# A change to a kernel

A Trainium2 kernel in raw Bass. Each change is traced through the code before it is run; then its result is given, and at the end why.

## The inputs

From the reference program:

~~~python
D_MODEL = 1024
BATCH = 1
SEQ = 256
DEPTH = 2
DEC_BATCH = 8
DEC_SEQ = 4
PAST_LEN = 1024
PAGE_SIZE = 128
N_EVEN = (DEPTH + 1) // 2
N_ODD = DEPTH // 2
D_FF = 2816
EPS = 1e-6
H_A = 8
DH_A = 64
H_IDX = 16
D_IDX = 64
TOPK_MAX = 256
IDX_Q_BLOCK = 64
H_B = 8
DH_B = 64
R_DECAY = 64
R_AAA = 64
R_GATE = 128
D_B_IN = 3 * H_B * DH_B + R_DECAY + R_AAA + R_GATE
LNX_EPS = 64e-5
H_C = 4
DK_C = 64
DV_C = 128
ROPE_BASE = 10000.0
H_D = 4
DK_D = 64
DV_D = 128
CONV_W = 4
CHUNK = 64
D_AB_IN = 3 * H_A * DH_A + H_IDX * D_IDX + D_IDX + H_IDX + D_B_IN
D_AB_OUT = H_A * DH_A + H_B * DH_B
D_CD_IN = 2 * H_C * DK_C + 2 * H_C * DV_C + 2 * H_D * DK_D + 2 * H_D * DV_D + 2 * H_D
D_CD_OUT = H_C * DV_C + H_D * DV_D
kernel_name = 'hybrid_dsa_rwkv7_retnet_mlstm_step'
F32 = jnp.float32
~~~

The reference program's inputs, by name, type and shape:

~~~text
x_prompt: float32 [1, 256, 1024]
x_sample: float32 [8, 4, 1024]
cache_k: float32 [1, 80, 128, 8, 64]
cache_v: float32 [1, 80, 128, 8, 64]
cache_kidx: float32 [1, 80, 128, 64]
state_rwkv: float32 [1, 8, 8, 64, 64]
state_shift: float32 [1, 8, 1792]
state_ret: float32 [1, 8, 4, 64, 128]
state_mlstm_C: float32 [1, 8, 4, 128, 64]
state_mlstm_n: float32 [1, 8, 4, 64]
state_mlstm_m: float32 [1, 8, 4]
state_conv: float32 [1, 8, 3, 512]
page_table: int32 [8, 8]
norm_g: float32 [2, 6, 1024]
ffn_wg: float32 [2, 2, 1024, 2816]
ffn_wu: float32 [2, 2, 1024, 2816]
ffn_wd: float32 [2, 2, 2816, 1024]
ab_w_in: float32 [1, 1024, 4432]
ab_w_out: float32 [1, 1024, 1024]
kidx_g: float32 [1, 64]
rwkv_mu: float32 [1, 1792]
rwkv_w0: float32 [1, 512]
rwkv_w2: float32 [1, 64, 512]
rwkv_a0: float32 [1, 512]
rwkv_a2: float32 [1, 64, 512]
rwkv_g2: float32 [1, 128, 512]
rwkv_kk: float32 [1, 512]
rwkv_ka: float32 [1, 512]
rwkv_rk: float32 [1, 8, 64]
rwkv_lnx_g: float32 [1, 512]
rwkv_lnx_b: float32 [1, 512]
cd_w_in: float32 [1, 1024, 3080]
cd_w_out: float32 [1, 1024, 1024]
ret_gn: float32 [1, 4, 128]
conv_w: float32 [1, 4, 512]
conv_b: float32 [1, 512]
mlstm_if_b: float32 [1, 2, 4]
mlstm_gn: float32 [1, 4, 128]
~~~

## The kernel

This version passes the check below. Parts that the changes do not touch are left out, as marked.

~~~python
from collections import namedtuple
from contextlib import ExitStack
import numpy as np
import concourse.bass as bass
from concourse import mybir
F32 = mybir.dt.float32
I32 = mybir.dt.int32
ALU = mybir.AluOpType
ACT = mybir.ActivationFunctionType
AX_X = mybir.AxisListType.X
P = 128
D_MODEL, D_FF = 1024, 2816
KT = D_MODEL // P
FT = D_FF // P
TP = 256
NB, TS = 8, 4
NS = NB * TS
NT = TP + NS
# ... lines 19 to 27 left out
        self.nc, self.ctx, self.ins, self.outs = nc, ctx, ins, outs
# ... lines 29 to 35 left out
        self.stores = 0
# ... lines 37 to 61 left out
        self.stored = sem("stored")
# ... lines 63 to 142 left out
def split_pair(c, dve, first, u, i=0):
# ... lines 144 to 189 left out
class Pre:
# ... lines 191 to 201 left out
    def act_sd(self, act, bank):
        c = self.c
        act.wait_ge(c.pre_sum, self.nth + 1)
        act.activation(self.sd[:, :], bank[:, 0:NT], ACT.Sqrt, scale=1.0 / D_MODEL,
                       bias=c.eps[:, 0:1]).then_inc(c.pre_sd, 1)
# ... lines 207 to 232 left out
class Tail:
# ... lines 234 to 264 left out
    def act(self, act, bank):
        c = self.c
        f2 = 1.0 / (self.factor * self.factor)
        act.wait_ge(c.post_sum, self.done + 1)
        act.activation(self.sd[:, :], bank[:, 0:QT], ACT.Sqrt, scale=f2 / D_MODEL,
                       bias=c.eps[:, 0:1] if f2 == 1 else c.eps[:, 1:2]).then_inc(c.post_sd, 1)
# ... lines 271 to 277 left out
    def dve(self, dve):
# ... lines 279 to 286 left out
        def scaled(n0, n1):
            r = c.banks[1][:, 0:NT].rearrange("p (a t) -> p a t", a=1).to_broadcast([P, n1 - n0, NT])
            c.links["dve"] += 1
            dve.tensor_tensor(self.t[:, n0:n1], self.yg[:, n0:n1], r, ALU.mult).then_inc(c.chain["dve"], 1)
# ... lines 291 to 378 left out
    first, first_down = c.pairs, c.downs
# ... lines 380 to 537 left out
        for half in range(2):
# ... lines 539 to 574 left out
def project_values(c, pe, pair, tile_done, tiles=(0, 1, 2), ks=range(KT)):
    pe.wait_ge(c.pair_split, pair + 2)
    for i in tiles:
        t0, n = TOK[i]
        for k in ks:
            cols = slice(t0, t0 + n)
# ... lines 581 to 590 left out
CH = 5
L = 64
NP_ = CH * L
# ... lines 594 to 601 stand in the diff
    S = {}
    for n in ("mix_loaded", "rows_loaded", "par_loaded", "state_loaded", "shift_ready", "mixed", "lora_in", "lora_sum", "lora_out", "ld_done", "w_done",
              "kk_sq", "kk_sum", "kk_max", "root_done", "inverse_done", "kk_all", "ar_done", "bk_done", "prod_done", "sv_done",
              "act_grp", "act_out", "dve_grp", "dve_out", "pw_sum", "pw_out", "pwt_sum", "pwt_out", "x_sum", "x_out",
              "rhs_sum", "rhs_out", "sa_sum", "sa_out", "y_sum", "y_out", "st_sum", "st_out",
              "i0_sum", "i0_out", "ub_done", "ss_sum", "ss_out", "mean_sum", "yc_done", "yc_sq", "var_all", "var_used", "ss_add", "zeroed"):
        S[n] = c.stage_sem(n + "_rk")
    mu = par[:, 0:14]
    w0, a0, kkw, ka, rk, lng, lnb, omka = (par[:, 14 + 4 * j:18 + 4 * j] for j in range(8))
    wa2 = idx.cmask[:, :, :].rearrange("p a n -> p (a n)")
    shiftT = idx.shared_cols[:, 0:14 * NB].rearrange("p (j b) -> p j b", b=NB)
    seg = c.rstd
# ... lines 614 to 621 stand in the diff
    AR = spare[:, 2 * HP * NP_:4 * HP * NP_].rearrange("p (a h n) -> p a h n", a=2, h=HP)
    BK = spare[:, 0:2 * HP * NP_].rearrange("p (h c a l) -> p h c a l", h=HP, c=CH, a=2)
    BKt = spare[:, 4 * HP * NP_:4 * HP * NP_ + CH * HP * P].rearrange("p (c h n) -> p c h n", c=CH, h=HP)
    G = c.down[:, :].rearrange("p s k m -> p (s k m)")[:, 0:CH * 2 * HP * P].rearrange("p (c q h n) -> p c q h n", c=CH, q=2, h=HP)
    MATS = CH * HP * L
# ... lines 627 to 633 stand in the diff
    pair_rows = spare[0:8, MATS:MATS + HP * P].rearrange("p (h n) -> p h n", h=HP)
    I0 = spare[:, MATS + HP * P:MATS + HP * P + 2 * HP * L].rearrange("p (h a n) -> p h a n", h=HP, a=2)[:, :, :, 0:NS]
    gmask = spare[:, 2048:2048 + 2 * P].rearrange("p (a n) -> p a n", a=2)
    av, Gt = ymix[:, 4:8], c.xscratch2[:, HP:2 * HP]
    spare = c.xscratch2[:, :].rearrange("p k t -> p (k t)")
    RHS, STt, RS = (spare[:, o:o + HP * L].rearrange("p (h l) -> p h l", h=HP) for o in (0, HP * L, 2 * HP * L))
    spare = pages[:, :].rearrange("p j n -> p (j n)")
    s0t = z[:, Z_R:Z_V].rearrange("p a t -> p (a t)")[:, 0:NB * HP * L].rearrange("p (b h l) -> p b h l", b=NB, h=HP)
# ... lines 642 to 648 stand in the diff
        return slice(q * 64, q * 64 + 64)
    def bc(ap, shape):
        return ap.to_broadcast(shape)
    def first_loads(pool):
        pool.wait_ge(A["wi_done"], 1)
        pool.wait_ge(A["ip_rel"], 16)
        for dst, src in ((par[:, 0:14 + 7 * HP], "rk_par"), (shiftT, "shiftT"), (seg[:, :], "seg"), (pair_cols, "pair_cols"), (bmask, "bmask"),
                         (id2, "id2"), (amask, "amask"), (gmask, "gmask")):
            pool.dma_start(dst, c.ins[src]).then_inc(S["mix_loaded"], 16)
    def lora_loads(pool):
        pool.wait_ge(A["mp_done"], 1)
        pool.dma_start(wa2, c.ins["wa2"]).then_inc(S["mix_loaded"], 16)
    def zeros(pool):
        pool.wait_ge(A["kv_used"], NB + 3)
        pool.memset(AR[:, :, :, NT:NP_], 0.0).then_inc(S["zeroed"], 1)
        pool.memset(BK[:, :, 4, :, NS:L], 0.0).then_inc(S["zeroed"], 1)
        pool.wait_ge(A["kv_used"], NB + 4)
        pool.memset(U[:, :, :, :, :], 0.0).then_inc(S["zeroed"], 1)
    def restricted_keys(pool):
        pool.wait_ge(S["x_out"], N_POWERS)
        for h in range(HP):
            pool.tensor_tensor(BKb[:, h], BKt[:, 4, h].rearrange("p (a n) -> p a n", a=1).to_broadcast([P, NB, P]),
                               bmask.rearrange("p (b a) -> p b a", a=1).to_broadcast([P, NB, P]), ALU.mult).then_inc(S["ub_done"], 1)
    def sample_decays(pool):
        for h in range(HP):
# ... lines 674 to 685 stand in the diff
        sp.wait_ge(S["shift_ready"], 1)
        sp.dma_start(c.outs["shift"], zlast[:, :, :]).then_inc(out.slot_free, 16)
        sp.wait_ge(S["dve_grp"], 15)
        send_pairs(c, sp, c.ins["w_ab_out"], 0, 1)
        sp.wait_ge(S["st_out"], 4)
        c.store(sp, c.outs["rwkv_p"], ST[:, 1])
        sp.wait_ge(S["y_sum"], 5)
        sp.wait_ge(S["ub_done"], HP)
# ... lines 694 to 715 stand in the diff
        ln(dve.tensor_scalar(e1, e1, -EXP_HALF, None, ALU.mult))
# ... lines 717 to 749 stand in the diff
    def chunks(dve, ln):
# ... lines 751 to 771 left out
        for it in range(1, 6):
# ... lines 773 to 796 left out
                dve.tensor_tensor(ST[:, 0], ps, wc, ALU.mult).then_inc(S["st_out"], 1)
# ... lines 798 to 800 left out
                dve.tensor_tensor(ST[:, c_ % 2], STt[:, :, :], wc, ALU.mult).then_inc(S["st_out"], 1)
# ... lines 802 to 841 left out
        dve.reciprocal(rows8, rows8).then_inc(S["inverse_done"], 1)
        sample_state(2)
        split_pair(c, dve, out.first, 1)
        for h in range(HP):
            dve.wait_ge(S["var_all"], h + 1)
            dve.tensor_tensor(f3[:, h], f3[:, h], B[2 + h % 2][:, 0:NT], ALU.mult).then_inc(S["var_used"], 1)
            dve.wait_ge(S["var_used"], h + 1)
            dve.tensor_tensor(ymix[:, 4 + h], f3[:, h], f1[:, h], ALU.add).then_inc(out.ymix_made, 1)
# ... lines 850 to 852 left out
        sample_state(3)
# ... lines 854 to 881 stand in the diff
            act.activation(Gt[:, h], free[h][:, 0:NT], ACT.Copy).then_inc(S["lora_out"], 1)
        act.wait_ge(S["zeroed"], 3)
# ... lines 884 to 897 left out
        for it in range(1, 6):
            src, dst = (it - 1) % 2, it % 2
# ... lines 900 to 934 left out
        for h in range(HP):
            act.wait_ge(S["yc_done"], h + 1)
            act.activation(f2[:, h], e2[:, h], ACT.Square).then_inc(S["yc_sq"], 1)
        act.wait_ge(S["i0_sum"], 2)
        act.activation(rows8, B[6][0:8, 0:NT], ACT.Sqrt, scale=1.0 / 64, bias=c.eps[0:8, 3:4]).then_inc(S["root_done"], 1)
        act.wait_ge(S["var_all"], HP)
        for h in range(HP):
            act.wait_ge(out.ymix_made, 2 + h)
# ... lines 943 to 952 stand in the diff
            mm = pe.matmul(B[1][0:8, 0:NT], pair_cols[:, h], f2[:, h], start=(h == 0), stop=(h == HP - 1))
        mm.then_inc(S["kk_sum"], 1)
# ... lines 955 to 974 stand in the diff
                pe.wait_ge(S["act_out"], c_ - 2)
# ... lines 976 to 981 left out
    def chunk_products(pe):
        pe.wait_ge(S["bk_done"], 1)
# ... lines 984 to 1022 left out
        for it in range(1, 6):
            src, dst = (it - 1) % 2, it % 2
# ... lines 1025 to 1148 left out
        def spread(h):
            if h >= 2:
                pe.wait_ge(S["var_used"], h - 1)
            pe.matmul(B[2 + h % 2][:, 0:NT], pair_rows[:, h], rows8, start=True, stop=True).then_inc(S["var_all"], 1)
# ... lines 1153 to 1161 left out
                out.product(pe, n, k_)
        for k_ in range(4, KT):
# ... lines 1164 to 1171 stand in the diff
N_POWERS = 1 + len(GROUPS[0]) + 4 * len(GROUPS[1])
NEG = -1.0e30
TAKEN = -3.0e38
KP = 64
KS = 256
# ... lines 1177 to 1183 stand in the diff
class IndexKeys:
    def __init__(self, c, ctx):
        self.table = c.sb("table", [1, NB * NPG], I32, ctx=ctx)
        self.keys = c.sb("index_keys", [P, NB, PAST], ctx=ctx)
        self.table_loaded, self.landed = c.stage_sem("table_loaded"), c.stage_sem("index_keys_landed")
        self.par_loaded = c.stage_sem("par_loaded_ds")
# ... lines 1190 to 1196 left out
        self.numbers = {}
    def read_numbers(self, sp, c, *sequences):
        for b in sequences:
            self.numbers[b] = [sp.value_load(self.table[0:1, bass.ds(b * NPG + j, 1)], min_val=0, max_val=c.n_pool - 1) for j in range(NPG)]
def dsa_stage(c, z, vtok, ymix, ymix_lo, idx, pre, joined):
    nc = c.nc
    npairs, stream, first = 16, c.ins["w_ab"], c.pairs
    assert first % RING == 2
    z_done, v_sum, rt_ready, v_done = (
        c.stage_sem(n + "_ab") for n in ("z_done", "v_sum", "rt_ready", "v_done"))
    c.limit = nc.sbuf_top
    S = {n: c.stage_sem(n + "_ds") for n in (
        "ki_sq", "ki_sum", "ki_sd", "ki_done", "wi_done", "qi_done", "qz_zero", "qz_done",
        "ip_sum", "ip_rel", "ip_acc", "is_sum", "is_rel", "is_used", "is_out",
        "tp_max", "tp_rep", "mp_done", "q_moved", "ts_max", "ts_rep", "ms_done",
        "sp_sum", "ri_done", "nb_done", "sp_exp", "pn_done", "pt_sum", "pt_out", "op_sum", "op_out",
        "ks_sum", "ks_out", "mb_sum", "mb_done", "ss_nb", "ss_exp", "ss_norm", "st_sum", "st_out", "pv_sum", "pv_out", "kv_used")}
    kv_landed = [c.stage_sem(f"kv_landed{i}") for i in range(6)]
    S["par_loaded"] = idx.par_loaded
    with ExitStack() as ctx:
# ... lines 1217 to 1224 left out
        shared = sb("shared", [P, 160 + 1536 + 16 + 2 * KEYS])
        early = ymix[:, 0:4].rearrange("p a t -> p (a t)")
# ... lines 1227 to 1229 left out
        qz = shared[:, 672:1696].rearrange("p (b h n) -> p b h n", b=NB, h=HP)
        iss, rank = (shared[0:NS, 1712 + i * KEYS:1712 + (i + 1) * KEYS] for i in range(2))
        zlast = sb("zlast", [P, 14, 1 + NB])
        spare = c.down[:, :].rearrange("p s k m -> p (s k m)")
# ... lines 1234 to 1257 left out
        rk = recurrence(c, z, ymix, ymix_lo, idx, S, par, zlast, shared, eight_pages, two_pages, joined)
        KEY_SLOTS = (0, 1, 2, 3, 0, 1, 2, 3)
        KEY_LOADS = (1, 1, 1, 1, 2, 2, 2, 2)
        VALUE_SLOTS = (4, 5, 0, 1, 2, 3, 4, 5)
        VALUE_LOADS = (1, 1, 3, 3, 3, 3, 2, 2)
# ... lines 1263 to 1268 left out
        B = c.banks
        q, k, qz_src, ki = z[:, 0:4], z[:, 4:8], z[:, 8:16], z[:, 30]
        def half(u):
            return slice(u * 64, u * 64 + 64)
# ... lines 1273 to 1287 stand in the diff
                             (idx.esel[:, :], "esel"), (idx.wmask[:, :, :], "wmask"), (idx.bsel[:, :, :], "bsel")):
                sp.dma_start(dst, c.ins[src]).then_inc(idx.par_loaded, 16)
            sp.wait_ge(idx.table_loaded, 16)
            idx.read_numbers(sp, c, 0, 1, 2, 3)
            sp.wait_ge(c.pair_done, first + npairs)
# ... lines 1293 to 1311 stand in the diff
                    load("cache_k", b, KEY_SLOTS[b], range(4 * u, 4 * u + 4))
            for u in range(2):
                sp.wait_ge(S["kv_used"], 6 + 2 * u)
# ... lines 1315 to 1318 left out
            sp.wait_ge(c.stored, 48)
# ... lines 1320 to 1324 left out
        def gpsimd(pool):
            pool.wait_ge(z_done, 1)
            pool.memset(qi[:, :, :, :, :], 0.0).then_inc(S["qz_zero"], 1)
            pool.wait_ge(c.pair_done, first + npairs + 2)
            pool.wait_ge(S["qz_zero"], 1)
            pool.memset(qz[:, :, :, :], 0.0).then_inc(S["qz_zero"], 1)
            rk.first_loads(pool)
            pool.wait_ge(S["is_out"], 2)
            for s in range(4):
# ... lines 1334 to 1339 stand in the diff
        def tensor(pe):
            def values_in(i, ks):
                project_values(c, pe, first + npairs, lambda i, mm: mm.then_inc(*((v_sum, 1) if i < 2 else (c.pair_done, 2))), (i,), ks)
            def index_scores(i):
                if i >= 2:
                    pe.wait_ge(S["ip_rel"], 2 * i - 2)
                for e in range(2):
                    for t in range(2):
                        p_ = (i + t) % 2
# ... lines 1349 to 1357 left out
            pe.wait_ge(S["par_loaded"], 112)
# ... lines 1359 to 1363 left out
            pe.wait_ge(S["wi_done"], 1)
            index_scores(0)
            for n in range(KT):
# ... lines 1367 to 1373 stand in the diff
            def weigh(n):
                g, ch = n // 3, n % 3
                c0, w = CHUNKS[ch]
# ... lines 1377 to 1381 left out
                else:
                    for s in range(4):
# ... lines 1384 to 1390 stand in the diff
                if ch == 0:
                    pe.wait_ge(idx.landed, 16 * NB * NPG)
                if n >= 3:
                    pe.wait_ge(S["is_rel"], n - 2)
                for e in range(2):
                    b = 2 * g + e
                    rhs = kix[:, b, c0:c0 + w] if ch < 2 else ki[:, TP:NT]
                    mm = pe.matmul(B[2 + n % 3][64 * e:64 * e + 64, 0:w], qi[:, b].rearrange("p a h t -> p (a h t)"), rhs, start=True, stop=True)
                mm.then_inc(S["is_sum"], 1)
# ... lines 1400 to 1406 stand in the diff
                    pe.wait_ge(S["pt_out"], h - 1)
# ... lines 1408 to 1411 left out
            def values(h):
                hp, p_ = h // 2, h % 2
# ... lines 1414 to 1459 left out
            pe.wait_ge(S["ms_done"], 1)
            pe.wait_ge(S["ks_out"], 6)
            for n in range(6):
                g, ch = n // 3, n % 3
                c0, w = CHUNKS[ch]
# ... lines 1465 to 1470 stand in the diff
                for m in range(3):
                    n = 3 * g + m
                    if n >= 3:
                        pe.wait_ge(S["st_out"], n - 2)
# ... lines 1475 to 1483 left out
            def sample_values(seqs, js):
                g = seqs[0] // 4
                for j in js:
                    for b in seqs:
                        cols = slice(32 * (b % 4), 32 * (b % 4) + 32)
                        if j < NPG:
                            mm = pe.matmul(B[5 + g][cols, :], pts[:, g, j, cols], page_of(VALUE_SLOTS[b], j), start=(j == 0), stop=False)
                        else:
                            mm = pe.matmul(B[5 + g][cols, :], pts[0:NS, g, 8, cols], vtok[0:NS, 2, :], start=False, stop=True)
                return mm
            def pages_landed(seqs):
                for b in seqs:
# ... lines 1496 to 1517 stand in the diff
            rk.chunk_products(pe)
# ... lines 1519 to 1523 left out
        def scalar(act):
            pre.act_sd(act, B[6])
            act.wait_ge(z_done, 1)
            act.dma_start(idx.table[:, :], c.ins["table"]).then_inc(idx.table_loaded, 16)
            act.wait_ge(idx.table_loaded, 16)
# ... lines 1529 to 1533 left out
            def value_rows(i):
                n = TOK[i][1]
                if i < 2:
                    act.wait_ge(v_sum, i + 2)
                else:
                    act.wait_ge(c.pair_done, first + npairs + 2)
                act.activation(vtok[0:n, i], B[4 + i][0:n, :], ACT.Copy, scale=rt[0:n, i:i + 1]).then_inc(v_done, 1)
# ... lines 1541 to 1547 left out
            act.activation(kisd[:, :], B[0][:, 0:NT], ACT.Sqrt, scale=1.0 / 64, bias=c.eps[:, 0:1]).then_inc(S["ki_sd"], 1)
            for n in range(16):
# ... lines 1550 to 1552 left out
                act.activation(rel4[:, n % 4], B[n % 4][:, :], ACT.Relu).then_inc(S["ip_rel"], 1)
# ... lines 1554 to 1560 stand in the diff
                act.wait_ge(S["is_sum"], n + 1)
# ... lines 1562 to 1567 stand in the diff
                    act.activation(sc[:, g, c0:c0 + w], B[5 + ch][:, 0:w], ACT.Copy).then_inc(S["ks_out"], 1)
# ... lines 1569 to 1584 left out
                    keys_out(0)
# ... lines 1586 to 1591 stand in the diff
            def weights_out(g):
                for m in range(3):
                    act.wait_ge(S["st_sum"], 3 * g + m + 1)
                    if m < 2:
                        act.activation(pts[:, g, 4 * m:4 * m + 4], B[m][:, :].rearrange("p (j r) -> p j r", j=4), ACT.Copy).then_inc(S["st_out"], 1)
                    else:
                        act.activation(pts[0:NS, g, 8], B[m][0:NS, 0:P], ACT.Copy).then_inc(S["st_out"], 1)
            def values_out(g):
# ... lines 1600 to 1608 stand in the diff
            rk.chunks_out(act)
        def vector(dve):
            def ln(ins):
                c.link(dve, "dve", ins)
            project_dve(c, dve, z, z_done, npairs, npairs + 2, first, pre)
            dve.wait_ge(S["par_loaded"], 112)
# ... lines 1615 to 1648 left out
                    dve.match_replace(out=work[:, t], in_to_replace=t8[:, t], in_values=work[:, t], imm_value=TAKEN).then_inc(S["tp_rep"], 1)
# ... lines 1650 to 1661 stand in the diff
                ln(dve.tensor_reduce(mx[:, bf], B[bf][:, :].rearrange("p (t n) -> p t n", t=2), AX_X, ALU.max))
                dve.tensor_scalar(nb_[:, bf], mx[:, bf], -SCALE_A, None, ALU.mult).then_inc(S["nb_done"], 1)
# ... lines 1664 to 1667 left out
            def out(hp):
                dve.wait_ge(S["op_sum"], 2 * hp + 2)
                dve.tensor_copy(ymix[:, hp, 0:TP], B[4][:, 0:TP]).then_inc(S["op_out"], 1)
            dve.wait_ge(S["is_used"], 12)
# ... lines 1672 to 1676 left out
            def top_eight(i):
                if i:
                    dve.wait_ge(S["ts_rep"], i)
                dve.max(sq[:, 8 * i:8 * i + 8], wq).then_inc(S["ts_max"], 1)
                if i < QW // 8 - 1:
                    dve.wait_ge(S["ts_max"], i + 1)
                    dve.match_replace(out=wq, in_to_replace=sq[:, 8 * i:8 * i + 8], in_values=wq, imm_value=TAKEN).then_inc(S["ts_rep"], 1)
            def merge_quarters():
# ... lines 1685 to 1691 left out
                while d >= 1:
                    av, bv = (x.rearrange("p (m e d) -> p m e d", e=2, d=d) for x in (a, b))
                    dve.tensor_tensor(bv[0:96, :, 0], av[0:96, :, 0], av[0:96, :, 1], ALU.max)
                    last = dve.tensor_tensor(bv[0:96, :, 1], av[0:96, :, 0], av[0:96, :, 1], ALU.min)
                    if d == 1:
                        last.then_inc(S["ts_max"], 1)
                    else:
# ... lines 1699 to 1705 stand in the diff
                ln(dve.scalar_tensor_tensor(pb_[quarter(0)], moved[quarter(0)], -1.0, pa_[quarter(0)], ALU.mult, ALU.max))
                ln(dve.tensor_reduce(kth[:, :], pb_[quarter(0)], AX_X, ALU.min))
# ... lines 1708 to 1720 stand in the diff
                    if i == ROUNDS[h] + 1:
                        norm(h)
                if ROUNDS[h] == ROUNDS[h + 1]:
# ... lines 1724 to 1730 left out
            def masked(g):
                for ch, (c0, w) in enumerate(CHUNKS):
                    n = 3 * g + ch
                    dve.wait_ge(S["ks_out"], n + 1)
                    dve.wait_ge(S["mb_sum"], n + 1)
                    dve.tensor_tensor(sc[:, g, c0:c0 + w], sc[:, g, c0:c0 + w], B[6 + n % 2][:, 0:w], ALU.add).then_inc(S["mb_done"], 1)
            def largest(g):
                dve.wait_ge(S["mb_done"], 3 * g + 3)
                ln(dve.tensor_reduce(mxs[:, g:g + 1], sc[:, g], AX_X, ALU.max))
                dve.tensor_scalar(nbs[:, g:g + 1], mxs[:, g:g + 1], -SCALE_A, None, ALU.mult).then_inc(S["ss_nb"], 1)
            def divided(g):
                dve.wait_ge(S["ss_exp"], g + 1)
# ... lines 1743 to 1752 stand in the diff
                dve.wait_ge(S["pv_sum"], g + 1)
                for h in range(8):
                    src = B[6 * g][half(h % 2), (h // 2) * P:(h // 2) * P + P].rearrange("p (b h t) -> p b h t", b=4, h=8)
                    last = dve.tensor_copy(ymix[half(h % 2), h // 2, TP + 16 * g:TP + 16 * g + 16].rearrange("p (b t) -> p b t", t=TS), src[:, :, h])
# ... lines 1757 to 1763 left out
class CdParams:
    def __init__(self, c, ctx):
        def sb(n, shape, src=None):
# ... lines 1767 to 1787 left out
    def load(self, c, eng):
        for t, src in self.loads:
            eng.dma_start(t[:], c.ins[src]).then_inc(self.loaded, 16)
def cd_stage(c, z, vtok, ymix, ymix_lo, params, pre, out):
    npairs, stream, first = 8, c.ins["w_cd"], c.pairs
    assert first % RING == 0
    z_done, v_sum, rt_sum, rt_ready, v_done, gates_raw = (
        c.sem(n + "_cd") for n in ("z_done", "v_sum", "rt_sum", "rt_ready", "v_done", "gates_raw"))
    GATES, VC, VD, OUT = npairs, npairs + 1, npairs + 3, npairs + 5
    ymix_made, ymix_high, ymix_split = out.ymix_made, out.ymix_high, out.ymix_split
    states_stored, wt_made = out.slot_free, c.sem("wt_made_cd")
    S = {n: c.sem(n + "_cm") for n in (
        "n_loaded", "rs_loaded", "c_loaded", "rot_sum", "rope_done", "qdec_done", "ext_pad", "conv_out", "conv_done", "silu_done",
        "gate_x", "gate_ln", "gate_arg", "gate_exp", "s_sum", "s_out", "kt_sum", "kt_out", "y_sum", "y_out", "rp_sum", "rp_out",
        "vb_done", "rn_sum", "rn_out", "gut_sum", "m_sum", "e_arg", "e_exp", "qk_sum", "a_done", "emj_sum", "emj_out", "sq_sum", "qsc_done",
        "wt_sum", "c_kept", "kd_sum", "kd_out", "num_sum", "h_done", "cp_sum", "cp_out", "kb_done", "cn_sum", "cn_out", "n_sum", "n_out",
        "mean_sum", "yc_done", "yc_sq", "var_sum", "var_sd", "var_rows", "var_all", "var_used", "gates_done", "padded")}
    with ExitStack() as ctx:
# ... lines 1806 to 1808 left out
        p_ = params
# ... lines 1810 to 1812 left out
        spare = c.ring[:, :].rearrange("p s a k m -> p (s a k m)")
        c0 = c.in_pair_hi("c0_cm", [P, NB, 4, 64], 0)[:, :, :, :]
# ... lines 1815 to 1851 left out
        B = c.banks
        vc, vd = vtok[:, 0:3], vtok[:, 3:6]
        Q, K, GC, OG = z[:, 0:2], z[:, 2:4], z[:, 4:8], z[:, 12:16]
        def half(u):
            return slice(u * 64, u * 64 + 64)
# ... lines 1857 to 1860 left out
        def sync(sp):
# ... lines 1862 to 1869 left out
            def out_pair(u):
                slot = (first + OUT + u) % RING
# ... lines 1872 to 1911 left out
            def ln(ins):
                c.link(dve, "dve", ins)
# ... lines 1914 to 2113 left out
        def scalar(act):
            def value_rows(w, i):
                n = TOK[i][1]
                if i < 2:
                    act.wait_ge(v_sum, 2 * w + i + 1)
                else:
                    act.wait_ge(c.pair_done, first + (VC, VD)[w] + 2)
                act.activation(vtok[0:n, 3 * w + i], B[4 + i][0:n, :], ACT.Copy, scale=rt[0:n, i:i + 1]).then_inc(v_done, 1)
# ... lines 2122 to 2394 left out
        self.c, self.name, self.first, self.ymix_lo, self.banks = c, name, first, ymix_lo, banks
# ... lines 2396 to 2416 left out
    first = c.pairs
# ... lines 2418 to 2537 left out
    cols = np.concatenate([q, k, qi, zb, ki, ki, wi, np.zeros((D_MODEL, 112), np.float32)], 1)
# ... lines 2539 to 2606 left out
    last = np.concatenate([TP - 1 - np.arange(TP), np.tile(TS - 1 - np.arange(TS), P // TS)]).reshape(3, P).T
# ... lines 2608 to 2636 left out
    pair = (np.arange(8)[:, None, None] == 2 * np.arange(4)[:, None] + q[None]).astype(np.float32)
# ... lines 2638 to 2676 left out
    ins = {name: nc.dram_tensor(f"in_{name}", a.shape, _mybir.dt.from_np(a.dtype), kind="ExternalInput").ap()
           for name, a in laid.items()}
# ... lines 2679 to 2683 left out
~~~

## The check

Each version is built for the chip and then run in the instruction-level simulator with its race detector on. The run must end, and the outputs must be finite and agree with the reference within bounds. A version can fail by a data race, a semaphore race, a deadlock, NaN or inf, wrong values, a read of memory that it has not written, or a refusal by the build. The simulator fills memory that was never written with NaN and refuses most reads of bytes that still belong to an earlier tile.

## Change 1, to the kernel above

~~~diff
--- before.py
+++ after.py
@@ -594,8 +594,9 @@
 HP = 4
 Z_R, Z_K, Z_V, Z_WA, Z_G = 16, 20, 24, 28, 29
 EXP_HALF = float(np.exp(-0.5))
+MIXED = 27
 Recurrence = namedtuple("Recurrence", (
-    "first_loads", "lora_loads", "zeros", "restricted_keys", "sample_decays", "rows_load", "last_loads", "stores", "inputs", "chunks", "lora_inputs", "lora_out", "decays", "chunks_out",
+    "first_loads", "lora_loads", "zeros", "restricted_keys", "sample_decays", "mixing", "last_tokens", "rates_taken", "rows_load", "last_loads", "stores", "inputs", "chunks", "decay_inputs", "lora_out", "decays", "chunks_out",
     "decay_products", "key_squares", "rate_products", "key_norms", "value_products", "chunk_products"))
 def recurrence(c, z, ymix, ymix_lo, idx, A, par, zlast, shared, pages, small, out):
     nc = c.nc
@@ -614,8 +615,9 @@
     spare = idx.wmask[:, :, :].rearrange("p a n -> p (a n)")
     pair_cols, bmask = spare[:, 0:8 * HP].rearrange("p (h n) -> p h n", h=HP), spare[:, 8 * HP:8 * HP + NB]
     id2, amask = z[:, 31, 0:L], z[:, 31, L:3 * L].rearrange("p (a n) -> p a n", a=2)
-    D, lw = z[:, 0:14], z[:, 14:16]
-    e1, e2, e3 = D[:, 0:4], D[:, 4:8], D[:, 8:12]
+    lw = z[:, 14:16]
+    e1, e2, e3 = z[:, 0:4], z[:, 4:8], z[:, 8:12]
+    decay_in, gate_in = z[0:64, Z_WA], z[:, Z_G]
     f1, f2, f3 = (shared[:, i * HP * NT:(i + 1) * HP * NT].rearrange("p (h t) -> p h t", h=HP) for i in range(3))
     rows8 = shared[0:8, 3 * HP * NT:3 * HP * NT + NT]
     spare = c.ring[:, :].rearrange("p s a k m -> p (s a k m)")
@@ -627,7 +629,7 @@
     spare = idx.keys[:, :].rearrange("p b n -> p (b n)")
     PW, PWT = ([spare[:, o:o + MATS].rearrange("p (m l) -> p m l", l=L) for o in os] for os in ((0, MATS), (2 * MATS, 3 * MATS)))
     U = spare[:, 4 * MATS:6 * MATS].rearrange("p (c q h l) -> p c q h l", c=CH, q=2, h=HP)
-    g2 = spare[:, 6 * MATS:6 * MATS + 512]
+    g2 = z[:, 12:14].rearrange("p a t -> p (a t)")[:, 0:512]
     BKb = spare[:, 0:HP * NB * P].rearrange("p (h b n) -> p h b n", h=HP, b=NB)
     spare = c.xscratch[:, :].rearrange("p k t -> p (k t)")
     X = spare[:, 0:MATS].rearrange("p (n l) -> p n l", l=L)
@@ -642,7 +644,7 @@
     AKV = spare[:, NB * HP * L:NB * HP * L + MATS].rearrange("p (c h l) -> p c h l", c=CH, h=HP)
     ST = small[:, 0:2 * HP * L].rearrange("p (a h l) -> p a h l", a=2, h=HP)
     B = c.banks
-    free = [B[2], B[3], B[4], B[7]]
+    free, early = [B[2], B[3], B[4], B[7]], [B[3], B[4], B[6], B[7]]
     r, k, v = z[:, Z_R:Z_R + 4], z[:, Z_K:Z_K + 4], z[:, Z_V:Z_V + 4]
     yT = f3
     def half(q):
@@ -674,12 +676,42 @@
             pool.wait_ge(S["ss_add"], h + 1)
             pool.tensor_tensor(s0t[:, :, h], s0t[:, :, h], bc(e1[:, h, TP + TS - 1:NT:TS].rearrange("p (b a) -> p b a", a=1), [P, NB, L]),
                                ALU.mult).then_inc(S["ss_out"], 1)
+    def mixing(pool):
+        pool.wait_ge(S["mix_loaded"], 16 * 9)
+        pool.wait_ge(S["shift_ready"], 1)
+        zz = z[:, 16:30]
+        n = 0
+        def step(out_, in0, in1, op):
+            nonlocal n
+            if n:
+                pool.wait_ge(S["mixed"], n)
+            pool.tensor_tensor(out_, in0, in1, op).then_inc(S["mixed"], 1)
+            n += 1
+        def rates(j0, j1, w):
+            return mu[:, j0:j1].rearrange("p (j a) -> p j a", a=1).to_broadcast([P, j1 - j0, w])
+        d = shared[:, 0:2 * (TP - 1)].rearrange("p (j t) -> p j t", j=2)
+        for j in range(0, 14, 2):
+            pair = zz[:, j:j + 2]
+            step(d, pair[:, :, 0:TP - 1], pair[:, :, 1:TP], ALU.subtract)
+            step(d, d, rates(j, j + 2, TP - 1), ALU.mult)
+            step(pair[:, :, 1:TP], pair[:, :, 1:TP], d, ALU.add)
+        first = shared[:, 0:14].rearrange("p (j a) -> p j a", a=1)
+        step(first, zz[:, :, 0:1], rates(0, 14, 1), ALU.mult)
+        step(zz[:, :, 0:1], zz[:, :, 0:1], first, ALU.subtract)
+        ds = shared[:, 0:14 * NS].rearrange("p (j n) -> p j n", j=14)
+        d4 = shared[:, 0:14 * NS].rearrange("p (j b t) -> p j b t", j=14, t=TS)
+        zs = zz[:, :, TP:NT].rearrange("p a (b t) -> p a b t", t=TS)
+        step(d4[:, :, :, 1:TS], zs[:, :, :, 0:TS - 1], zs[:, :, :, 1:TS], ALU.subtract)
+        step(d4[:, :, :, 0], shiftT[:, :, :], zs[:, :, :, 0], ALU.subtract)
+        step(ds, ds, rates(0, 14, NS), ALU.mult)
+        step(zz[:, :, TP:NT], zz[:, :, TP:NT], ds, ALU.add)
+        assert n == MIXED
     def rows_load(sp):
         sp.wait_ge(A["op_sum"], 8)
         sp.dma_start(pair_rows, c.ins["pair_rows"]).then_inc(S["rows_loaded"], 16)
+        sp.wait_ge(A["ms_done"], 1)
+        sp.dma_start(g2, c.ins["g2"]).then_inc(S["par_loaded"], 16)
     def last_loads(sp):
-        sp.wait_ge(A["kv_used"], NB + 4)
-        sp.dma_start(g2, c.ins["g2"]).then_inc(S["par_loaded"], 16)
         sp.wait_ge(S["prod_done"], HP)
         sp.dma_start(s0t, c.ins["s0t"]).then_inc(S["state_loaded"], 16)
     def stores(sp):
@@ -694,22 +726,14 @@
         send_pairs(c, sp, c.ins["w_ab_out"], 1, 3)
         sp.wait_ge(S["ss_out"], HP)
         c.store(sp, c.outs["rwkv_s"], s0t[:, :, :, :])
-    def inputs(dve, ln):
-        dve.wait_ge(S["mix_loaded"], 16 * 9)
-        dve.wait_ge(c.stored, 48)
+    def last_tokens(dve):
         zz = z[:, 16:30]
         dve.tensor_copy(zlast[:, :, 0:1], zz[:, :, TP - 1:TP])
-        ln(dve.tensor_copy(zlast[:, :, 1:1 + NB], zz[:, :, TP + TS - 1:NT:TS]))
-        dve.tensor_scalar(omka, ka, -1.0, 1.0, ALU.mult, ALU.add)
-        dve.tensor_tensor(D[:, :, 1:TP], zz[:, :, 0:TP - 1], zz[:, :, 1:TP], ALU.subtract).then_inc(S["shift_ready"], 1)
-        dve.tensor_scalar(D[:, :, 0:1], zz[:, :, 0:1], -1.0, None, ALU.mult)
-        Ds = D[:, :, TP:NT].rearrange("p a (b t) -> p a b t", t=TS)
-        zs = zz[:, :, TP:NT].rearrange("p a (b t) -> p a b t", t=TS)
-        dve.tensor_tensor(Ds[:, :, :, 1:TS], zs[:, :, :, 0:TS - 1], zs[:, :, :, 1:TS], ALU.subtract)
-        ln(dve.tensor_tensor(Ds[:, :, :, 0], shiftT[:, :, :], zs[:, :, :, 0], ALU.subtract))
-        for j in [12, 13, 4, 5, 6, 7, 0, 1, 2, 3, 8, 9, 10, 11]:
-            ins = dve.scalar_tensor_tensor(zz[:, j], D[:, j], mu[:, j:j + 1], zz[:, j], ALU.mult, ALU.add).then_inc(S["mixed"], 1)
-        dve.wait_ge(S["mixed"], 14)
+        dve.tensor_copy(zlast[:, :, 1:1 + NB], zz[:, :, TP + TS - 1:NT:TS]).then_inc(S["shift_ready"], 1)
+    def inputs(dve, ln):
+        dve.wait_ge(S["mixed"], MIXED)
+        dve.wait_ge(c.stored, 48)
+        ln(dve.tensor_scalar(omka, ka, -1.0, 1.0, ALU.mult, ALU.add))
         for h in range(HP):
             dve.tensor_scalar(f1[:, h], k[:, h], kkw[:, h:h + 1], None, ALU.mult).then_inc(S["kk_sq"], 1)
         dve.wait_ge(S["lora_out"], HP)
@@ -717,33 +741,35 @@
         for h in range(HP):
             last = dve.tensor_tensor_scan(e2[:, h], seg[:, :], e1[:, h], 0.0, ALU.mult, ALU.add)
         ln(last)
+        dve.tensor_tensor(e3, e2, e1, ALU.subtract).then_inc(S["kk_max"], 1)
+        dve.wait_ge(S["lora_out"], 2 * HP)
+        for h in range(HP):
+            last = dve.tensor_scalar(f3[:, h], av[:, h], ka[:, h:h + 1], omka[:, h:h + 1], ALU.mult, ALU.add)
+        ln(last)
+        ln(dve.tensor_tensor(k, k, f3[:, :, :], ALU.mult))
         dve.wait_ge(S["kk_sum"], 1)
         dve.tensor_scalar(rows8, B[1][0:8, 0:NT], 1e-24, None, ALU.max).then_inc(S["kk_max"], 1)
-        dve.tensor_tensor(e3, e2, e1, ALU.subtract).then_inc(S["kk_max"], 1)
+        def scaled(slot_of, a):
+            for q in range(2):
+                for c0, c1, n in ((0, 4, L), (4, 5, NS)):
+                    cols = slice(c0 * L, c0 * L + (c1 - c0) * n)
+                    last = dve.tensor_tensor(BK[half(q), :, c0:c1, slot_of(q), 0:n],
+                                             a[half(q), :, cols].rearrange("p h (c l) -> p h c l", l=n),
+                                             e2[half(q), :, cols].rearrange("p h (c l) -> p h c l", l=n), ALU.mult)
+            return last
+        dve.wait_ge(S["w_done"], 3)
+        dve.wait_ge(S["zeroed"], 2)
+        dve.tensor_tensor(AR[:, 1, :, 0:NT], r, e1, ALU.mult)
+        scaled(lambda q: 1 - q, k)
         dve.wait_ge(S["root_done"], 1)
         dve.reciprocal(rows8, rows8).then_inc(S["inverse_done"], 1)
         for h in range(HP):
             dve.wait_ge(S["kk_all"], h + 1)
             last = dve.tensor_tensor(f1[:, h], f1[:, h], free[h][:, 0:NT], ALU.mult)
         ln(last)
-        dve.wait_ge(S["lora_out"], 2 * HP)
-        dve.tensor_tensor(f2[:, :, :], f1[:, :, :], av[:, :, :], ALU.mult)
-        for h in range(HP):
-            last = dve.tensor_scalar(f3[:, h], av[:, h], ka[:, h:h + 1], omka[:, h:h + 1], ALU.mult, ALU.add)
-        ln(last)
-        ln(dve.tensor_tensor(k, k, f3[:, :, :], ALU.mult))
-        dve.wait_ge(S["w_done"], 3)
-        dve.wait_ge(S["zeroed"], 2)
-        dve.scalar_tensor_tensor(AR[:, 0, :, 0:NT], f1[:, :, :], -1.0, e3, ALU.mult, ALU.mult)
-        dve.tensor_tensor(AR[:, 1, :, 0:NT], r, e1, ALU.mult).then_inc(S["ar_done"], 1)
-        for q in range(2):
-            for slot, a in ((q, f2), (1 - q, k)):
-                for c0, c1, n in ((0, 4, L), (4, 5, NS)):
-                    cols = slice(c0 * L, c0 * L + (c1 - c0) * n)
-                    last = dve.tensor_tensor(BK[half(q), :, c0:c1, slot, 0:n],
-                                             a[half(q), :, cols].rearrange("p h (c l) -> p h c l", l=n),
-                                             e2[half(q), :, cols].rearrange("p h (c l) -> p h c l", l=n), ALU.mult)
-        last.then_inc(S["bk_done"], 1)
+        dve.scalar_tensor_tensor(AR[:, 0, :, 0:NT], f1[:, :, :], -1.0, e3, ALU.mult, ALU.mult).then_inc(S["ar_done"], 1)
+        ln(dve.tensor_tensor(f2[:, :, :], f1[:, :, :], av[:, :, :], ALU.mult))
+        scaled(lambda q: q, f2).then_inc(S["bk_done"], 1)
         dve.wait_ge(S["bk_done"], 1)
         for h in range(HP):
             dve.scalar_tensor_tensor(e2[:, h], r[:, h], rk[:, h:h + 1], k[:, h], ALU.mult, ALU.mult).then_inc(S["prod_done"], 1)
@@ -854,28 +880,27 @@
         dve.wait_ge(out.slot_free, 16)
         split_pair(c, dve, out.first, 2)
         split_pair(c, dve, out.first, 3)
-    def lora_inputs(act):
-        act.wait_ge(S["mixed"], 2)
-        act.activation(lw[0:64, 0], z[0:64, Z_WA], ACT.Tanh).then_inc(S["lora_in"], 1)
-        act.activation(lw[:, 1], z[:, Z_G], ACT.Sigmoid).then_inc(S["lora_in"], 1)
+    def decay_inputs(act):
+        act.wait_ge(S["mixed"], MIXED)
+        act.activation(decay_in, decay_in, ACT.Tanh).then_inc(S["lora_in"], 1)
     def lora_out(act):
-        act.wait_ge(S["mixed"], 14)
+        act.activation(gate_in, gate_in, ACT.Sigmoid).then_inc(S["lora_in"], 1)
         for h in range(HP):
             act.wait_ge(S["lora_sum"], h + 1)
-            act.activation(e1[:, h], free[h][:, 0:NT], ACT.Sigmoid, bias=w0[:, h:h + 1]).then_inc(S["lora_out"], 1)
+            act.activation(e1[:, h], early[h][:, 0:NT], ACT.Sigmoid, bias=w0[:, h:h + 1]).then_inc(S["lora_out"], 1)
+        for h in range(HP):
+            act.wait_ge(S["lora_sum"], HP + h + 1)
+            act.activation(av[:, h], early[h][:, 0:NT], ACT.Sigmoid, bias=a0[:, h:h + 1]).then_inc(S["lora_out"], 1)
+    def decays(act):
         act.wait_ge(S["kk_sq"], HP)
         act.activation(f2[:, :, :], f1[:, :, :], ACT.Square).then_inc(S["ld_done"], 1)
-        for h in range(HP):
-            act.wait_ge(S["lora_sum"], HP + h + 1)
-            act.activation(av[:, h], free[h][:, 0:NT], ACT.Sigmoid, bias=a0[:, h:h + 1]).then_inc(S["lora_out"], 1)
         act.wait_ge(S["kk_max"], 1)
-        act.activation(rows8, rows8, ACT.Sqrt).then_inc(S["root_done"], 1)
-    def decays(act):
-        act.wait_ge(S["kk_max"], 2)
         act.activation(e3, e3, ACT.Exp).then_inc(S["w_done"], 1)
         act.activation(e1, e2, ACT.Exp).then_inc(S["w_done"], 1)
         act.wait_ge(S["w_done"], 2)
         act.activation(e2, e2, ACT.Exp, scale=-1.0).then_inc(S["w_done"], 1)
+        act.wait_ge(S["kk_max"], 2)
+        act.activation(rows8, rows8, ACT.Sqrt).then_inc(S["root_done"], 1)
     def chunks_out(act):
         for h in range(HP):
             act.wait_ge(S["lora_sum"], 2 * HP + h + 1)
@@ -943,10 +968,11 @@
             act_mask(act, c.xhi[:, 4 + h], ymix[:, 4 + h]).then_inc(out.ymix_high, 1)
     def decay_products(pe):
         pe.wait_ge(S["mix_loaded"], 16 * 9)
-        pe.wait_ge(A["st_out"], 6)
-        pe.wait_ge(S["lora_in"], 2)
+        pe.wait_ge(S["lora_in"], 1)
+        pe.wait_ge(A["mb_done"], 6)
+        pe.wait_ge(A["op_out"], 4)
         for h in range(HP):
-            pe.matmul(free[h][:, 0:NT], wa2[0:64, h * P:h * P + P], lw[0:64, 0], start=True, stop=True).then_inc(S["lora_sum"], 1)
+            pe.matmul(early[h][:, 0:NT], wa2[0:64, h * P:h * P + P], decay_in, start=True, stop=True).then_inc(S["lora_sum"], 1)
     def key_squares(pe):
         pe.wait_ge(S["ld_done"], 1)
         for h in range(HP):
@@ -955,20 +981,22 @@
     def rate_products(pe):
         for h in range(HP):
             pe.wait_ge(S["lora_out"], h + 1)
-            pe.matmul(free[h][:, 0:NT], wa2[64:128, h * P:h * P + P], z[64:128, Z_WA], start=True, stop=True).then_inc(S["lora_sum"], 1)
+            pe.matmul(early[h][:, 0:NT], wa2[64:128, h * P:h * P + P], z[64:128, Z_WA], start=True, stop=True).then_inc(S["lora_sum"], 1)
     def key_norms(pe):
-        pe.wait_ge(S["lora_out"], 2 * HP)
         pe.wait_ge(S["rows_loaded"], 16)
         pe.wait_ge(S["inverse_done"], 1)
         for h in range(HP):
             pe.matmul(free[h][:, 0:NT], pair_rows[:, h], rows8, start=True, stop=True).then_inc(S["kk_all"], 1)
+    def rates_taken(pe):
+        pe.wait_ge(S["lora_out"], 2 * HP)
     def value_products(pe):
+        pe.wait_ge(S["lora_in"], 2)
         pe.wait_ge(S["par_loaded"], 16)
         pe.wait_ge(S["ar_done"], 1)
         for h in range(HP):
-            pe.matmul(free[h][:, 0:NT], g2[:, h * P:h * P + P], lw[:, 1], start=True, stop=True).then_inc(S["lora_sum"], 1)
+            pe.matmul(free[h][:, 0:NT], g2[:, h * P:h * P + P], gate_in, start=True, stop=True).then_inc(S["lora_sum"], 1)
         pe.wait_ge(S["lora_out"], 3 * HP)
-        pe.wait_ge(S["mixed"], 14)
+        pe.wait_ge(S["mixed"], MIXED)
         for c_ in range(CH):
             n = L if c_ < 4 else NS
             if c_ >= 3:
@@ -1164,8 +1192,8 @@
             for n in range(4):
                 out.product(pe, n, k_)
         pe.wait_ge(S["ss_add"], HP)
-    return Recurrence(first_loads=first_loads, lora_loads=lora_loads, zeros=zeros, restricted_keys=restricted_keys, sample_decays=sample_decays, rows_load=rows_load, last_loads=last_loads, stores=stores,
-                      inputs=inputs, chunks=chunks, lora_inputs=lora_inputs, lora_out=lora_out, decays=decays, chunks_out=chunks_out,
+    return Recurrence(first_loads=first_loads, lora_loads=lora_loads, zeros=zeros, restricted_keys=restricted_keys, sample_decays=sample_decays, mixing=mixing, last_tokens=last_tokens, rates_taken=rates_taken, rows_load=rows_load, last_loads=last_loads, stores=stores,
+                      inputs=inputs, chunks=chunks, decay_inputs=decay_inputs, lora_out=lora_out, decays=decays, chunks_out=chunks_out,
                       decay_products=decay_products, key_squares=key_squares, rate_products=rate_products, key_norms=key_norms, value_products=value_products,
                       chunk_products=chunk_products)
 GROUPS = (((0, 8), (8, 16), (16, 20)), ((0, 8), (8, 16)))
@@ -1177,7 +1205,7 @@
 PAST = 1024
 NPG = 8
 QW = KS + 8
-ROUNDS = (0, 3, 14, 17, 28, 31, 33, 33, 33)
+ROUNDS = (6, 10, 14, 23, 27, 31, 33, 33, 33)
 KEYS = PAST + NS
 CHUNKS = ((0, 512), (512, 512), (PAST, NS))
 SCALE_A = 64 ** -0.5
@@ -1273,15 +1301,15 @@
         def quarter(s):
             return slice(s * NS, s * NS + NS)
         def sync(sp):
-            def load(src, b, slot, js=range(NPG)):
+            def load(src, b, slot, js=range(NPG), signal=None):
                 for j in js:
                     sp.dma_start(page_of(slot, j),
-                                 c.ins[src][bass.ds(idx.numbers[b][j], 1)].rearrange("a p n -> (a p) n")).then_inc(kv_landed[slot], 16)
+                                 c.ins[src][bass.ds(idx.numbers[b][j], 1)].rearrange("a p n -> (a p) n")).then_inc(kv_landed[slot if signal is None else signal], 16)
             def load_halves(src, b, slots_of, used):
                 for u in range(2):
                     sp.wait_ge(S["kv_used"], used - 1 + u)
                     for e in range(2):
-                        load(src, b + e, slots_of[b + e], range(4 * u, 4 * u + 4))
+                        load(src, b + e, slots_of[b + e], range(4 * u, 4 * u + 4), 4 + u)
             send_pair_loop(c, sp, stream, RING, 3)
             send_pairs(c, sp, stream, 16, 2)
             for dst, src in ((idx.kidg[:, :], "kidg"), (idx.cmask[:, :, :], "cmask"), (idx.nmask[:, :], "nmask"), (idx.nmask32[:, :], "nmask32"),
@@ -1293,19 +1321,19 @@
             load("cache_k", 0, KEY_SLOTS[0])
             load("cache_v", 1, VALUE_SLOTS[1])
             idx.read_numbers(sp, c, 4, 5)
+            for u in range(4):
+                sp.wait_ge(S["is_sum"], 3 * u + 2)
+                load("cache_k", 2 + u // 2, KEY_SLOTS[2 + u // 2], range(4 * (u % 2), 4 * (u % 2) + 4))
+            sp.wait_ge(S["is_used"], 12)
             sp.wait_ge(c.pair_done, first + npairs + 2)
             load("cache_k", 1, KEY_SLOTS[1])
+            load("cache_v", 0, VALUE_SLOTS[0])
+            idx.read_numbers(sp, c, 6)
+            idx.read_numbers(sp, c, 7)
             sp.wait_ge(v_done, 3)
             c.store(sp, c.outs["v_p"], vtok[:, 0:2])
             c.store(sp, c.outs["v_s"], vtok[0:NS, 2])
             c.store(sp, c.outs["k"], z[:, 4:8])
-            for u in range(4):
-                sp.wait_ge(S["is_sum"], 3 * u + 2)
-                load("cache_k", 2 + u // 2, KEY_SLOTS[2 + u // 2], range(4 * (u % 2), 4 * (u % 2) + 4))
-            sp.wait_ge(S["is_used"], 12)
-            load("cache_v", 0, VALUE_SLOTS[0])
-            idx.read_numbers(sp, c, 6)
-            idx.read_numbers(sp, c, 7)
             for u in range(2):
                 sp.wait_ge(S["kv_used"], 2 + 2 * u)
                 for b in range(4, 8):
@@ -1334,6 +1362,7 @@
                 pool.dma_start(iss[:, s * KS:(s + 1) * KS], iq[quarter(s), 0:KS]).then_inc(S["q_moved"], 16)
                 pool.dma_start(iss[:, PAST + s * 8:PAST + s * 8 + 8], iq[quarter(s), KS:QW]).then_inc(S["q_moved"], 16)
             rk.lora_loads(pool)
+            rk.mixing(pool)
             rk.zeros(pool)
             rk.restricted_keys(pool)
             rk.sample_decays(pool)
@@ -1367,7 +1396,6 @@
                 values_in(1, range(n, n + 1))
                 if n < 7:
                     index_scores(n + 1)
-            values_in(2, range(KT))
             pe.wait_ge(S["qi_done"], 1)
             pe.wait_ge(S["wi_done"], 1)
             pe.wait_ge(S["ip_rel"], 16)
@@ -1384,7 +1412,7 @@
                         mm = pe.matmul(B[5][quarter(s), KS:QW], wsel[:, g], rel[:, n % 3, 8 * s:8 * s + 8],
                                        start=False, stop=(g == 3), skip_group_check=True)
                 mm.then_inc(S["is_used"], 1)
-            pe.wait_ge(v_done, 3)
+            pe.wait_ge(v_done, 2)
             for n in range(12):
                 g, ch = n // 3, n % 3
                 c0, w = CHUNKS[ch]
@@ -1400,7 +1428,7 @@
                 if n >= 1:
                     weigh(n - 1)
             weigh(11)
-            pe.wait_ge(S["wi_done"], 1)
+            values_in(2, range(KT))
             def probs_out(h):
                 pe.wait_ge(S["pn_done"], h + 1)
                 if h >= 2:
@@ -1465,6 +1493,7 @@
                 if n >= 2:
                     pe.wait_ge(S["mb_done"], n - 1)
                 pe.matmul(B[6 + n % 2][:, 0:w], bsel[:, g], iss[:, c0:c0 + w], start=True, stop=True).then_inc(S["mb_sum"], 1)
+            rk.decay_products(pe)
             pe.wait_ge(S["pt_out"], 8)
             def weights_transposed(g):
                 pe.wait_ge(S["ss_norm"], g + 1)
@@ -1496,22 +1525,23 @@
                     pe.wait_ge(kv_landed[VALUE_SLOTS[b]], 128 * VALUE_LOADS[b])
             weights_transposed(0)
             pe.wait_ge(S["st_out"], 3)
+            pe.wait_ge(v_done, 3)
             pages_landed(range(4))
             sample_values(range(4), range(4)).then_inc(S["kv_used"], 1)
+            rk.rate_products(pe)
             weights_transposed(1)
             sample_values(range(4), range(4, NPG + 1)).then_inc(S["kv_used"], 2)
-            rk.decay_products(pe)
+            rk.key_squares(pe)
             pe.wait_ge(S["st_out"], 6)
+            rk.rates_taken(pe)
             pages_landed((4, 5))
-            sample_values((4, 5), range(3))
-            rk.key_squares(pe)
-            sample_values((4, 5), range(3, 6))
-            rk.rate_products(pe)
-            sample_values((4, 5), range(6, NPG + 1)).then_inc(S["kv_used"], 1)
-            pages_landed((6, 7))
-            sample_values((6, 7), range(2))
-            rk.key_norms(pe)
-            sample_values((6, 7), range(2, NPG + 1)).then_inc(S["kv_used"], 1)
+            for u in range(2):
+                for b in (6, 7):
+                    pe.wait_ge(kv_landed[VALUE_SLOTS[b]], 128 * (VALUE_LOADS[b] - 1) + 64 * (u + 1))
+                if u == 0:
+                    sample_values(range(4, 8), range(4))
+                    rk.key_norms(pe)
+            sample_values(range(4, 8), range(4, NPG + 1)).then_inc(S["kv_used"], 2)
             rk.value_products(pe)
             heads_transposed(0)
             heads_transposed(1)
@@ -1554,7 +1584,6 @@
                 if n == 3:
                     value_rows(0)
             value_rows(1)
-            value_rows(2)
             act.wait_ge(S["ip_acc"], 32)
             for n in range(12):
                 w = CHUNKS[n % 3][1]
@@ -1562,6 +1591,7 @@
                 if n >= 3:
                     act.wait_ge(S["is_used"], n - 2)
                 act.activation(rel[:, n % 3, 0:w], B[2 + n % 3][:, 0:w], ACT.Relu).then_inc(S["is_rel"], 1)
+            value_rows(2)
             def keys_out(g):
                 for ch, (c0, w) in enumerate(CHUNKS):
                     act.wait_ge(S["ks_sum"], 4 * g + 4)
@@ -1586,6 +1616,7 @@
             norm(7)
             pt_out(act, 7)
             keys_out(1)
+            rk.decay_inputs(act)
             for g in range(2):
                 act.wait_ge(S["ss_nb"], g + 1)
                 act.activation(sc[:, g], sc[:, g], ACT.Exp, scale=SCALE_A, bias=nbs[:, g:g + 1], accum_out=rss[:, g:g + 1]).then_inc(S["ss_exp"], 1)
@@ -1600,9 +1631,8 @@
                 act.wait_ge(S["kv_used"], NB + 2 * g + 3)
                 act.activation(pa_flat[:, g], B[5 + g][:, :], ACT.Copy).then_inc(S["pv_out"], 1)
             weights_out(0)
+            rk.lora_out(act)
             weights_out(1)
-            rk.lora_inputs(act)
-            rk.lora_out(act)
             rk.decays(act)
             values_out(0)
             values_out(1)
@@ -1650,12 +1680,14 @@
             dve.wait_ge(S["tp_rep"], n)
             ln(dve.tensor_scalar(work[:, :, :], work[:, :, :], -2.0e38, NEG, ALU.is_gt, ALU.mult))
             dve.tensor_tensor(mp[:, :, :], work[:, :, :], cmask[:, :, :], ALU.add).then_inc(S["mp_done"], 1)
-            dve.wait_ge(S["qz_zero"], 2)
-            for h in range(HP):
-                for p_ in range(2):
-                    last = dve.tensor_copy(qz[half(p_), :, h, (2 * h + p_) * TS:(2 * h + p_) * TS + TS],
-                                           q[half(p_), h, TP:NT].rearrange("p (b t) -> p b t", t=TS))
-            last.then_inc(S["qz_done"], 1)
+            def sample_queries():
+                dve.wait_ge(S["qz_zero"], 2)
+                rk.last_tokens(dve)
+                for h in range(HP):
+                    for p_ in range(2):
+                        last = dve.tensor_copy(qz[half(p_), :, h, (2 * h + p_) * TS:(2 * h + p_) * TS + TS],
+                                               q[half(p_), h, TP:NT].rearrange("p (b t) -> p b t", t=TS))
+                last.then_inc(S["qz_done"], 1)
             def head(h):
                 bf = h % 2
                 dve.wait_ge(S["sp_sum"], h + 1)
@@ -1699,7 +1731,7 @@
                         ln(last)
                     a, b = b, a
                     d //= 2
-            def select():
+            def threshold():
                 dve.wait_ge(S["ts_max"], QW // 8 + 1)
                 ln(dve.tensor_copy(moved[quarter(0)], pa_[quarter(2)]))
                 dve.wait_ge(S["q_moved"], 128)
@@ -1708,13 +1740,19 @@
                 ln(dve.tensor_scalar(above, iss[:, :], kth[:, 0:1], None, ALU.is_gt))
                 dve.tensor_reduce(n_above[:, :], above, AX_X, ALU.add)
                 ln(dve.tensor_scalar(iss[:, :], iss[:, :], kth[:, 0:1], None, ALU.is_equal))
+            def select():
                 dve.tensor_scalar(n_equal[:, :], n_above[:, :], -1.0, float(KS), ALU.mult, ALU.add)
                 ln(dve.tensor_tensor_scan(rank[:, :], c.ones[0:NS, 0:1].to_broadcast([NS, KEYS]), iss[:, :], 0.0, ALU.mult, ALU.add))
                 ln(dve.scalar_tensor_tensor(rank[:, :], rank[:, :], n_equal[:, 0:1], iss[:, :], ALU.is_le, ALU.mult))
                 ln(dve.tensor_tensor(rank[:, :], rank[:, :], above, ALU.add))
                 ln(dve.tensor_scalar(iss[:, :], rank[:, :], -NEG, NEG, ALU.mult, ALU.add))
                 dve.tensor_tensor(iss[:, PAST:KEYS], iss[:, PAST:KEYS], nmask32[:, :], ALU.add).then_inc(S["ms_done"], 1)
+            for i in range(ROUNDS[0]):
+                top_eight(i)
+            sample_queries()
             for h in range(8):
+                if h == 7:
+                    threshold()
                 head(h)
                 for i in range(ROUNDS[h], ROUNDS[h + 1]):
                     top_eight(i)
@@ -1743,10 +1781,10 @@
                 ln(dve.reciprocal(ris[:, g:g + 1], rss[:, g:g + 1]))
                 dve.tensor_scalar(sc[:, g], sc[:, g], ris[:, g:g + 1], None, ALU.mult).then_inc(S["ss_norm"], 1)
             masked(0)
+            masked(1)
             largest(0)
-            masked(1)
+            largest(1)
             divided(0)
-            largest(1)
             divided(1)
             rk.inputs(dve, ln)
             for g in range(2):
~~~

### Trace

1. Hunks in order.
 - Names: `MIXED = 27`; new callbacks `mixing`, `last_tokens`, `rates_taken`, `decay_inputs`.
 - `e1,e2,e3` become `z[:, 0:12]` slices; `decay_in`, `gate_in` sit in place in `z`; `g2` moves to `z[:, 12:14]`; `early` is banks 3, 4, 6, 7.
 - Pool `mixing` on `z[:, 16:30]`, scratch `shared[:, 0:510]`; `g2` load moves to `rows_load`.
 - DVE `inputs` is reordered; `last_tokens` writes `zlast`, increments `shift_ready`.
 - ACT and PE LoRA callbacks are reordered, with `lora_in`, `lora_out`, `lora_sum`, `kk_max`.
 - `ROUNDS` changes; sync `load` gains `signal`, so `load_halves` increments `kv_landed[4 + u]`; sync loads are reordered.
 - `values_in(2)` and `value_rows(2)` move later.
 - PE's sample value loop is regrouped, with new waits on `kv_landed`.
 - DVE: `sample_queries`, `threshold` split out, `masked(1)` before `largest(0)`.

2. Pool mixing count. Seven pairs give 3 steps each, 21; `first` gives 2; samples give 4. Total 27 = `MIXED`. First trip j=0: d = z[t-1]-z[t], times mu, added to z[1:256]. Last j=12 is the same. Column 0 is then z0 - z0*mu, still raw because only 1:256 was written. Samples use raw `zs` and `shiftT`. Each step waits for the previous one, so the Q7 cores are ordered. All operands are SBUF. The arithmetic closes.

3. Does mixing overwrite something live in `shared`? It writes columns 0:510. `qz` starts at 672, `iss` at 1712, so neither is hit. Of the printed views outside mixing only `f1` lies over 0:672, and DVE writes it after its wait for `MIXED`; others may be in left-out lines. Mixing waits `shift_ready` 1, sent after DVE's wait on `is_used` 12, and that count comes after the last use of `qi` and `wsel` on PE. The left-out names leave only that much to say.

4. Does mixing overwrite the raw tokens before `zlast` copies them? Two DVE copies run in queue order and the second carries `shift_ready`; the ScalarE/VectorE queues are strict FIFO by the Trainium skill's page PSUM — Partial Sum Buffer. The later copy completes after the first in that scheme, and `pool.wait_ge(S["shift_ready"], 1)` closes it.

5. In-place tanh: `decay_in` is partitions 0:64 of `z[:, 28]`; `rate_products` reads 64:128. Disjoint. `decay_products` waits `lora_in` 1, `value_products` waits 2. Closed.

6. `g2` in `z[:, 12:14]`: 576 columns hold 512. The old content, part of `qz_src` and then `sq`, `moved` and `pa_`, is consumed before `ms_done`, which the load waits for. `value_products` waits `par_loaded` 16. `e2` (over `k`, which is being stored) is written by DVE only after `c.stored` 48. Closed.

7. Banks. `decay_products` writes 3, 4, 6, 7. `mb_done` 6 frees 6 and 7; `op_out` 4 frees 4; the eighth head's values need its transposed probabilities out, and `lora_in` comes after `pt_out(act, 7)` on ACT, so 3 is free. `weights_transposed` uses banks 0 to 2 by `weights_out`; `sample_values` g=0 uses bank 5, g=1 bank 6. Is bank 6 read by ACT while g=1 starts? `rk.rates_taken(pe)` waits `lora_out` 8 first. `key_squares` writes bank 1, after `ld_done`, which ACT sends after `weights_out(1)`. Closed.

8. Deadlock test. ACT `lora_out` needs `lora_sum` 8, PE gives 4 in `decay_products` and 4 in `rate_products`, each after the matching `lora_out`. `weights_transposed(1)` follows `rate_products`, and ACT's `weights_out(1)` follows `lora_out`. DVE `inputs` needs `lora_out` 8, `kk_sum`, `w_done` 3, `zeroed` 2; Pool's zeros need `kv_used` 11, posted before `key_squares`. ACT gets `kk_max` 1 from e3, then 2 from rows8. No cycle appears.

9. `kv_used` totals: 8, then 9, 11, 13. `values_out(1)` waits 8+2+3 = 13. Pool's NB+4 = 12 is met at 13. Closed.

10. Landing counts for sequences 6 and 7. `VALUE_SLOTS` gives slots 4 and 5, `VALUE_LOADS` is 2. Sequences 0 and 1 each put 8 pages x 16 = 128 on semaphores 4 and 5. The second loads must bring both to 256. `load_halves` issues, for u=0, pages 0-3 of b and b+1, now all on `kv_landed[4]`: 8 DMAs, 128. For u=1, pages 4-7 of both go on `kv_landed[5]`: 128. The call site is left out, but the hard 4 + u together with the totals 256 on slots 4 and 5 fits the pair (6, 7) only; using it for other pairs would starve the 128*3 waits of slots 0 to 3.

11. Does PE wait in the same terms? It waits `kv_landed[VALUE_SLOTS[b]], 128 * (VALUE_LOADS[b] - 1) + 64 * (u + 1)`. At u=0: semaphore 4 >= 192 and semaphore 5 >= 192. At u=1: both >= 256. So the threshold still counts as if each semaphore belonged to one sequence, while the increments are grouped by half.

12. Effect at u=0: semaphore 4 moves 128 to 256 by eight DMAs in flight together, and 192 is met by any 64 of their 128 increments. `sample_values(range(4, 8), range(4))` then reads pages 0-3 of both 6 and 7, needing all eight. Semaphore 5 >= 192 is likewise met by any part of eight second-half DMAs. The Trainium skill's page DMA: Bandwidth & Descriptors states that when DMAs in flight share one semaphore, an intermediate wait can pass before an earlier one has fully landed. Does semaphore 5 rescue it? The same page says completion is not FIFO per issuing engine, so no.

13. Could all eight be ordered otherwise? The landing wait just before u=0 is `pages_landed((4, 5))`, slots 2 and 3, and it covers none of the eight. The full 256 is waited for only after the first reads. It does not close: the wait at 192 can be met by different increments, and the matmuls on pages 0-3 of sequence 7 may read bytes still being written.

14. Remaining sync moves: key loads under `is_sum` precede `pair_done`; PE's `values_in(2)` follows `weigh(11)`, so sync's `is_used` 12 wait comes first on both. `vtok[:, 2]` is covered by `v_done` 3 before `sample_values`. `ROUNDS` still ends at 33, and `sample_queries` follows six rounds with `qz_zero` awaited. No fault found.

15. Weighing: mixing and the banks close; the printed fault is the 192 wait on semaphores 4 and 5. It is first a wait that several sets of concurrent DMA increments can meet, and only behind it a data race on the pages. The forecast is a semaphore race.

Verdict before the run: it fails with a semaphore race (chance of passing: 10 in 100).

### Result

The version failed with a semaphore race.

~~~text
SemaphoreRace: PE (I-3396) waits for semaphore $203 kv_landed4 >= 192, which can be met by SP (I-1237) (incremented it to 144), SP (I-1238) (incremented it to 160), SP (I-1239) (incremented it to 176), SP (I-1240) (incremented it to 192) and also by SP (I-1241) (incremented it to 208), SP (I-1242) (incremented it to 224), SP (I-1243) (incremented it to 240), SP (I-1244) (incremented it to 256): on hardware the wait may pass after either.
~~~

## Trying a fix

Steps 11 to 13 found this. The message's `kv_landed4 >= 192` is the u=0 wait for b=6, and I-1237 to I-1244, 144 to 256, are the eight half loads. The repair must wait for each half's own semaphore, `kv_landed[4 + u]`, at its full 256.

~~~diff
--- before.py
+++ after.py
@@ -1537,6 +1537,5 @@
             pages_landed((4, 5))
             for u in range(2):
-                for b in (6, 7):
-                    pe.wait_ge(kv_landed[VALUE_SLOTS[b]], 128 * (VALUE_LOADS[b] - 1) + 64 * (u + 1))
+                pe.wait_ge(kv_landed[4 + u], 256)
                 if u == 0:
                     sample_values(range(4, 8), range(4))
~~~

Each semaphore holds 128 from the first values, already awaited by `pages_landed(range(4))`, and gains 128 from its half, so 256 needs all eight DMAs. The wait at u=0 covers pages 0-3 of sequences 6 and 7, that at u=1 pages 4-7. No count moves. The left-out `load_halves` call is likely for this pair only. What may still fail is a second fault behind the first, such as mixing's scratch in `shared`, whose other users may be in left-out lines. Chance of passing: 77 in 100.

The patched version passed the check.

The run confirms that waiting for 256 on `kv_landed4` removes the reported race, and no second fault showed; the patched version was not run on a chip. The patch cures the fault and keeps the grouping by halves, so the products on pages 0 to 3 still need no second-half load. That `load_halves` serves this pair alone was a guess at a left-out call. The patch also drops the first-half wait for 192 on `kv_landed5`, which was partial in the same way and guarded no page that those products read. The waits at `u = 1` had no fault: before the patch they already asked for 256 on both semaphores, and the patch leaves out only the one on `kv_landed4`, which `u = 0` now covers. No other printed wait needs mending.

## Why change 1 failed

The deciding rule comes from the message and from the Trainium skill's page DMA: Bandwidth & Descriptors: DMAs in flight sharing one semaphore can fill an intermediate count before a given one has landed, and completion is not FIFO per issuing engine. A chip could therefore read stale value pages (not run). The original kernel kept one semaphore per slot and, in `pages_landed`, waited for its full count.

The trace in hindsight. Steps 10 to 13 decided it, and the message and the passing run bear them out for the first-half wait. The message also bears out step 10's reading that all eight first-half loads go to one semaphore.

Step 8 is false in "each after the matching `lora_out`": the four products in `decay_products` wait for `mix_loaded`, `lora_in`, `mb_done` and `op_out`; only the four in `rate_products` wait for `lora_out`.

Step 12 is too wide in "any part of eight second-half DMAs": 192 on semaphore 5 needs 64 of their 128 increments, from whichever of them they come. Step 4 infers completion order from a queue's FIFO order. Steps 3, 7 and 14 rest partly on left-out lines; the patched version keeps those parts and met no simulator fault there. The data race that step 15 places behind the semaphore race did not show in the patched version, whose full wait orders those reads too.

To carry over. When a change regroups which DMAs increment a semaphore, recompute every wait on it from the new group: with several DMAs in flight on one semaphore, only the full total shows that each has landed.
